# A change to a kernel

A Trainium2 kernel in Tile. Each change is traced through the code before it is run; then its result is given, and at the end why.

## The inputs

From the reference program:

~~~python
D_MODEL = 1024
BATCH = 1
SEQ = 1024
DEPTH = 2
N_MIXERS = 2
N_A_LAYERS = (DEPTH + 1) // 2
N_B_LAYERS = DEPTH // 2
NORM_EPS = 1e-5
D_FF = 4 * D_MODEL
N_MOD = 6
S5_WIDTH = D_MODEL
S5_GROUP = 16
S5_GROUPS = S5_WIDTH // S5_GROUP
S5_STATE = 64
S5_CHUNK = 128
S5_DT_MIN = 0.001
S5_DT_MAX = 0.1
M2_D_INNER = 2 * D_MODEL
M2_HEADDIM = 64
M2_HEADS = M2_D_INNER // M2_HEADDIM
M2_GROUPS = 4
M2_HPG = M2_HEADS // M2_GROUPS
M2_STATE = 128
M2_CONV = 4
M2_CHUNK = 128
M2_CONV_DIM = M2_D_INNER + 2 * M2_GROUPS * M2_STATE
M2_IN_DIM = M2_D_INNER + M2_CONV_DIM + M2_HEADS
M2_DT_MIN = 0.001
M2_DT_MAX = 0.1
kernel_name = 'hybrid_s5_ssd_adaln_trunk'
~~~

The reference program's inputs, by name, type and shape:

~~~text
x: float32 [1, 1024, 1024]
c: float32 [1, 1024]
ada_w: float32 [2, 1024, 6144]
ada_b: float32 [2, 6144]
norm_mix_g: float32 [2, 1024]
norm_mlp_g: float32 [2, 1024]
mlp_w1: float32 [2, 1024, 4096]
mlp_w2: float32 [2, 4096, 1024]
s5_w_in: float32 [1, 1024, 1024]
s5_lambda_re: float32 [1, 64, 64]
s5_lambda_im: float32 [1, 64, 64]
s5_log_dt: float32 [1, 64]
s5_b_re: float32 [1, 64, 64, 16]
s5_b_im: float32 [1, 64, 64, 16]
s5_c_re: float32 [1, 64, 16, 64]
s5_c_im: float32 [1, 64, 16, 64]
s5_d: float32 [1, 1024]
s5_w_glu: float32 [1, 1024, 2048]
s5_b_glu: float32 [1, 2048]
m2_w_in: float32 [1, 1024, 5152]
m2_conv_w: float32 [1, 4, 3072]
m2_conv_b: float32 [1, 3072]
m2_dt_bias: float32 [1, 32]
m2_a_log: float32 [1, 32]
m2_d: float32 [1, 32]
m2_norm_g: float32 [1, 2048]
m2_w_out: float32 [1, 2048, 1024]
final_norm_g: float32 [1024]
~~~

## The kernel

This version passes the check below. Parts that the changes do not touch are left out, as marked.

~~~python
import math
import struct
from contextlib import ExitStack
from types import SimpleNamespace
import concourse.bass as bass
import concourse.tile as tile
from concourse import mybir
from concourse.masks import make_identity
from concourse._compat import with_exitstack
F32 = mybir.dt.float32
F32R = mybir.dt.float32r
I32 = mybir.dt.int32
AF = mybir.ActivationFunctionType
ALU = mybir.AluOpType
PSUM = bass.MemoryType.PSUM
DRAM = bass.MemoryType.DRAM
P = 128
D = 1024
L = 1024
HT = 512
KT = D // P
EARLY = 5
DOWN = "b11", "t3", "t2", "b22", "t1", "t4", "b21"
UPS = 14
EPS = 1e-5
MAGIC = 12582912.0
TWO_PI = 6.283185
C_ADAB = 0
C_GMIX = 96
C_GMLP = 112
C_GFIN = 128
C_BGLU = 136
C_CONVW = 152
C_CONVB = 248
C_D = 272
C_NG = 288
C_N = 304
def bits(v):
    return struct.unpack("I", struct.pack("f", v))[0]
def unbits(v):
    return struct.unpack("f", struct.pack("I", v))[0]
def half_of(half):
    return slice(half * HT, half * HT + HT)
def blk(i, n=P):
    return slice(i * n, i * n + n)
def psum(K):
    K.turn += 1
    i = K.turn % (6 if K.wide else 4)
    if i >= 4:
        return K.pw.tile([P, 512], F32, tag="pw", name="pd")
    return (K.ps if i < 2 or not K.psb else K.psb).tile([P, 512], F32, tag="ps", name="pd")
def psw(K):
    return K.pw.tile([P, 512], F32, tag="pw", name="pm")
def tmp(K, name):
    return K.tmp.tile([P, 512], F32, tag="t", bufs=6, name=name)
def split(K, hi, lo, src):
    K.nc.scalar.copy(hi, src)
    K.nc.vector.tensor_tensor(lo, src, hi.bitcast(F32), op=ALU.subtract)
def unit(K, src, n=1024):
    return unit_of(K, unit_raw(K, src, n), n)
def unit_raw(K, src, n=1024):
    raw = K.raw.tile([P, 1024], F32, tag="raw", name="raw")[:, 0:n]
    K.nc.sync.dma_start(raw, src)
    return raw
def unit_of(K, raw, n=1024):
    K.wturn = (K.wturn + 1) % len(K.wring)
    wt = K.wring[K.wturn]
    hi = wt.tile([P, 1024], F32R, tag="whi", name="whi")[:, 0:n]
    lo = wt.tile([P, 1024], F32R, tag="wlo", name="wlo")[:, 0:n]
    split(K, hi, lo, raw)
    return hi, lo
def unit_ring(K, *pools):
    K.wring, K.wturn = list(pools), -1
def mm3(K, ps, terms, start=True, stop=True, more=False):
    n = len(terms)
    for i, (wh, wl, xh, xl) in enumerate(terms):
        K.nc.tensor.matmul(ps, wh, xh, start=start and i == 0, stop=False, skip_group_check=more)
        K.nc.tensor.matmul(ps, wh, xl, start=False, stop=False, skip_group_check=more)
        K.nc.tensor.matmul(ps, wl, xh, start=False, stop=stop and i == n - 1, skip_group_check=more)
def project(K, u, h, half, p=None, ks=range(KT)):
    p = p or psum(K)
    wh, wl = u
    terms = [(wh[:, blk(k)], wl[:, blk(k)], *h[k][half]) for k in ks]
    mm3(K, p, terms, ks[0] == 0, ks[-1] == KT - 1)
    return p
def rsqrt(K, y, v):
    V = K.nc.vector
    n = v.shape[1]
    i = K.tmp.tile([P, n], I32, tag="rsi", name="rsi")
    t = K.tmp.tile([P, n], F32, tag="rst", name="rst")
    V.tensor_scalar(i, v.bitcast(I32), 1, None, op0=ALU.logical_shift_right)
# ... lines 92 to 95 left out
        V.tensor_tensor(t, t, v, op=ALU.mult)
        V.scalar_tensor_tensor(y, t, 1.5, yy, op0=ALU.add, op1=ALU.mult)
        yy = y
def pss(K):
    return K.pss.tile([P, 512], F32, tag="pss", name="pn")
def spread(K, y, bank=pss):
    pb = bank(K)
    for j in range(4):
        K.nc.tensor.matmul(pb[:, blk(j)], y[:, j:j + 1].to_broadcast([P, P]), K.ident, start=True, stop=True)
    return pb
def rstd_half(K, xs, bank=pss, between=lambda: None):
    nc = K.nc
    ss = tmp(K, "ss")
    for k, xa in enumerate(xs):
        if k == 0:
            nc.scalar.activation(ss, xa, AF.Square)
        else:
            sq = tmp(K, "sq")
            nc.scalar.activation(sq, xa, AF.Square)
# ... lines 115 to 118 left out
    v = K.tmp.tile([P, 4], F32, tag="rsv", name="rsv")
    nc.vector.tensor_scalar(v, pt[:, 0:4], 1.0 / D, EPS, op0=ALU.mult, op1=ALU.add)
    y = K.tmp.tile([P, 4], F32, tag="rsy", name="rsy")
    rsqrt(K, y, v)
    between()
    return spread(K, y, bank)
def rstd_first(K, x, load):
    nc = K.nc
# ... lines 127 to 134 left out
    v = K.tmp.tile([P, 8], F32, tag="rfv", name="rfv")
    nc.vector.tensor_scalar(v, pt[:, 0:8], 1.0 / D, EPS, op0=ALU.mult, op1=ALU.add)
    y = K.tmp.tile([P, 8], F32, tag="rfy", name="rfy")
    rsqrt(K, y, v)
    return [spread(K, y[:, f * 4:f * 4 + 4], psw) for f in range(2)]
def norm_steps(K, x, half, each, bank, order):
    nc = K.nc
    ss = K.br.tile([P, HT], F32, tag="ss", name="ss", bufs=1)
    for n, k in enumerate(order):
        if n == 0:
            nc.scalar.activation(ss, x[k][half], AF.Square)
        else:
            sq = tmp(K, "sq")
            nc.scalar.activation(sq, x[k][half], AF.Square)
            nc.vector.tensor_tensor(ss, ss, sq, op=ALU.add)
        yield
    yield
    pt = bank(K)
    for j in range(4):
        nc.tensor.matmul(pt[:, j:j + 1], ss[:, blk(j)], K.ones, start=True, stop=True)
    v = K.tmp.tile([P, 4], F32, tag="rsv", name="rsv")
    nc.vector.tensor_scalar(v, pt[:, 0:4], 1.0 / D, EPS, op0=ALU.mult, op1=ALU.add)
    y = K.tmp.tile([P, 4], F32, tag="rsy", name="rsy")
    rsqrt(K, y, v)
    for _ in range(4):
        yield
    pb = spread(K, y, bank)
    yield
    for k in order:
        each(k, pb)
        yield
def norm_tile(K, x, h, pb, G, sh):
    t = tmp(K, "nt")
    K.nc.vector.scalar_tensor_tensor(t, x, G, pb, op0=ALU.mult, op1=ALU.mult)
    shift_split(K, t, h, sh)
def shift_split(K, t, h, sh):
    hi, lo = h
    K.nc.scalar.activation(hi, t, AF.Identity, bias=sh)
    K.nc.vector.scalar_tensor_tensor(lo, t, sh, hi.bitcast(F32), op0=ALU.add, op1=ALU.subtract)
def h_tile(K, k, half, s, dtype=F32R):
    nm = f"h{k}{half}{'hl'[s]}"
    return K.hp.tile([P, HT], dtype, tag=nm, name=nm)
def h_half(K, h, half):
    for k in range(KT):
        h[k][half] = (h_tile(K, k, half, 0), h_tile(K, k, half, 1))
def h_new():
    return [[None, None] for _ in range(KT)]
def x_tiles(pool, order=range(KT)):
    x = h_new()
    for k in order:
        for f in range(2):
            x[k][f] = pool.tile([P, HT], F32, tag=f"x{k}{f}", name=f"x{k}{f}")
    return x
def x_load(K, x, src, ks=range(KT)):
    for k in ks:
        for f in range(2):
            K.nc.sync.dma_start(x[k][f], src[k, :, half_of(f)])
def together(main, other, ratio):
    for _ in main:
        for _ in range(ratio):
            next(other, None)
def drain(gen):
    for _ in gen:
        pass
def mod_rows(K, pool, c):
    nc = K.nc
    t = K.raw.tile([P, 1024], F32, tag="raw", name="craw")
    nc.sync.dma_start(t, c.to_broadcast([P, D]))
    K.cond = pool.tile([P, D], F32, name="cond")
    nc.scalar.activation(K.cond, t, AF.Tanh, scale=0.5)
    nc.vector.scalar_tensor_tensor(K.cond, K.cond, 1.0, t, op0=ALU.add, op1=ALU.mult)
def mod_setup(K):
    nc = K.nc
    cc, tc = K.tmp.tile([P, 8], F32, tag="cc", name="cc"), K.tmp.tile([P, 8], F32, tag="ct", name="ct")
    nc.sync.dma_start(cc, K.io.ccol)
    nc.scalar.activation(tc, cc, AF.Tanh, scale=0.5)
    K.condc = K.const.tile([P, 8], F32, name="condc")
    nc.vector.scalar_tensor_tensor(K.condc, tc, 1.0, cc, op0=ALU.add, op1=ALU.mult)
    K.mod = K.const.tile([P, 96], F32, name="mod")
    K.G = K.const.tile([P, 32], F32, name="G")
def mod_block(K, ada, i, j):
    nc = K.nc
    o = i * 48 + j * 8
    acc = K.tmp.tile([P, 8], F32, tag="macc", name="macc")
# ... lines 219 to 226 left out
    if j in (1, 4):
        s = i * 2 + (j == 4)
        g0 = (C_GMLP if j == 4 else C_GMIX) + i * 8
        nc.vector.scalar_tensor_tensor(
            K.G[:, s * 8:s * 8 + 8], m, 1.0, K.cst[:, g0:g0 + 8], op0=ALU.add, op1=ALU.mult
        )
    yield
def mod_dot(K, w, acc):
    pool, bufs = (K.adap, K.nada) if K.adap else (K.raw, 4)
    r = pool.tile([P, 1024], F32, tag="ada" if K.adap else "raw", name="ada", bufs=bufs)
    K.nc.sync.dma_start(r, w)
    K.nc.vector.scalar_tensor_tensor(r, r, 1.0, K.cond, op0=ALU.mult, op1=ALU.mult, accum_out=acc)
def columns(K, rows, n):
    nc = K.nc
    row = K.wt.tile([P, 1024], F32, tag="whi", name="row")
    for f, r in enumerate(rows):
        nc.scalar.copy(row[0:1, half_of(f)], r[0:1])
    pt = pss(K)
    for j in range(n):
        nc.tensor.matmul(pt[:, j:j + 1], row[0:1, blk(j)], K.ones[0:1], start=True, stop=True)
    return pt
def mod_shift(K, w):
    nc = K.nc
    rows = [psum(K), psum(K)]
    for k in range(KT):
        r = K.adap.tile([P, 1024], F32, tag="ada", name="ada", bufs=K.nada)
        nc.sync.dma_start(r, w[k])
        for f in range(2):
            nc.tensor.matmul(
                rows[f][0:1], K.condc[:, k:k + 1], r[:, half_of(f)], start=k == 0, stop=k == KT - 1
            )
        yield
    pt = columns(K, rows, 8)
    nc.vector.scalar_tensor_tensor(
        K.mod[:, 0:8], pt[:, 0:8], 0.5, K.cst[:, C_ADAB:C_ADAB + 8], op0=ALU.mult, op1=ALU.add
    )
def mod_gate(K, ada, k):
    V = K.nc.vector
    acc = K.tmp.tile([P, 1], F32, tag="mac1", name="mac1")
    mod_dot(K, ada[0, 16 + k], acc)
    m = K.mod[:, 16 + k:17 + k]
    V.scalar_tensor_tensor(m, acc, 0.5, K.cst[:, C_ADAB + 16 + k:C_ADAB + 17 + k], op0=ALU.mult, op1=ALU.add)
    V.tensor_scalar(K.g1h[:, k:k + 1], m, 0.5, None, op0=ALU.mult)
def mods(K, ada, i, js):
    for j in js:
        yield from mod_block(K, ada, i, j)
def modv(K, i, j):
    return K.mod[:, i * 48 + j * 8:i * 48 + j * 8 + 8]
def up_save(K, x, half, save):
    for k in range(KT):
        K.nc.gpsimd.dma_start(save[k, :, half_of(half)], x[k][half])
def up_first(K, x, G, sh, save):
    nc, V = K.nc, K.nc.vector
    h = h_new()
    h_half(K, h, 0)
    up_save(K, x, 0, save)
    pb = rstd_half(K, [x[k][0] for k in range(KT)])
    for k in range(KT):
        t, (hi, lo) = x[k][0], h[k][0]
        V.scalar_tensor_tensor(t, t, G[:, k:k + 1], pb, op0=ALU.mult, op1=ALU.mult)
        nc.scalar.activation(hi, t, AF.Identity, bias=sh[:, k:k + 1])
        V.scalar_tensor_tensor(lo, t, sh[:, k:k + 1], hi.bitcast(F32), op0=ALU.add, op1=ALU.subtract)
    return SimpleNamespace(b11=[h[k][0] for k in range(4)], b21=[h[4 + k][0] for k in range(4)])
def up_second(K, pan, pool, x, G, sh, save):
    nc, V = K.nc, K.nc.vector
    def panel(nm):
        return [
            tuple(pool.tile([P, HT], F32R, tag=f"{nm}{j}{s}", name=f"{nm}{j}{s}") for s in "hl") for j in range(4)
        ]
    pan.b22 = [(h_tile(K, 4 + j, 1, 0), h_tile(K, 4 + j, 1, 1)) for j in range(4)]
    pan.t1 = [(h_tile(K, j, 1, 0), h_tile(K, j, 1, 1)) for j in range(4)]
    pan.t4, pan.t3, pan.t2 = panel("t4"), panel("t3"), panel("t2")
    up_save(K, x, 1, save)
    dsh = K.tmp.tile([P, 4], F32, tag="dsh", name="dsh")
    V.tensor_tensor(dsh, sh[:, 4:8], sh[:, 0:4], op=ALU.subtract)
    pb = rstd_half(K, [x[k][1] for k in range(KT)])
    for _ in range(4):
        yield
    for j in range(4):
        t11, t12, t21, t22 = x[j][0], x[j][1], x[4 + j][0], x[4 + j][1]
        for k in (j, 4 + j):
            V.scalar_tensor_tensor(x[k][1], x[k][1], G[:, k:k + 1], pb, op0=ALU.mult, op1=ALU.mult)
        V.tensor_tensor(t11, t12, t11, op=ALU.subtract)
        t2 = tmp(K, "t2")
        V.scalar_tensor_tensor(t2, t22, sh[:, 4 + j:5 + j], t11, op0=ALU.add, op1=ALU.subtract)
        split(K, *pan.t2[j], t2)
        V.scalar_tensor_tensor(t21, t21, sh[:, 4 + j:5 + j], t2, op0=ALU.add, op1=ALU.subtract)
        yield
    for j in range(4):
        t12, t22 = x[j][1], x[4 + j][1]
        V.scalar_tensor_tensor(t12, t22, dsh[:, j:j + 1], t12, op0=ALU.add, op1=ALU.subtract)
        split(K, *pan.t3[j], t12)
        if j % 2:
            yield
    for j in range(4):
        split(K, *pan.t1[j], x[j][0])
    yield
    for j in range(4):
        split(K, *pan.t4[j], x[4 + j][0])
    yield
    for j in range(4):
        shift_split(K, x[4 + j][1], pan.b22[j], sh[:, 4 + j:5 + j])
    yield
    yield
def of_pair(m):
    i = m // 2 * 4 + m % 2
    return i, i + 2
class Up:
    def __init__(self, K, w1, bscr, sscr, cscr):
        self.K, self.w1, self.bscr, self.sscr, self.cscr = K, w1, bscr, sscr, cscr
    def bank(self, m):
        K = self.K
        return (K.ps if m % 4 < 2 else K.psb).tile([P, 512], F32, tag="ps", name="px")
    def second_bank(self):
        return self.K.pw.tile([P, 512], F32, tag="pw", name="pv")
    def product(self, p, u, o, panel, start):
        w = [a[:, o:o + HT] for a in u]
        mm3(self.K, p, [(w[0][:, blk(j)], w[1][:, blk(j)], *panel[j]) for j in range(4)], start, more=True)
    def held(self, p, name, to=None):
        t = tmp(self.K, name)
        if to is None:
            self.K.nc.scalar.copy(t, p)
        else:
            self.K.nc.vector.tensor_tensor(t, to, p, op=ALU.add)
        return t
    def act(self, t, p=None, on_act=False):
        nc = self.K.nc
        if p is not None:
            nc.vector.tensor_tensor(t, t, p, op=ALU.add)
        if on_act:
            nc.scalar.activation(t, t, AF.Relu)
            nc.scalar.activation(t, t, AF.Square)
        else:
            nc.vector.scalar_tensor_tensor(t, t, 0.0, t, op0=ALU.max, op1=ALU.mult)
        return t
    def put(self, nm, m, t):
        self.K.nc.gpsimd.dma_start(self.bscr[DOWN.index(nm)][m // 2][m % 2], t)
    def minus(self, nm, m, a, b, to=None):
        t = to if to is not None else self.K.to.tile([P, HT], F32, tag="tt", name="tt", bufs=4)
        self.K.nc.vector.tensor_tensor(t, a, b, op=ALU.subtract)
        self.put(nm, m, t)
        return t
    def early(self, m, pan):
        nc = self.K.nc
        u0 = unit(self.K, self.w1[of_pair(m)[0]])
        X, Z = self.bank(m), self.second_bank()
        self.product(X, u0, 0, pan.b11, True)
        s1 = self.held(X, "s1")
        nc.gpsimd.dma_start(self.sscr[m], s1)
        self.product(Z, u0, HT, pan.b21, True)
        nc.gpsimd.dma_start(self.cscr[m], self.act(self.held(Z, "s1z", s1), None, True))
    def rows(self, m, pool, late):
        K, V, g = self.K, self.K.nc.vector, SimpleNamespace()
        r0, r1 = [unit_raw(K, self.w1[i]) for i in of_pair(m)]
        g.u0 = unit_of(K, r0) if late else None
        a22 = pool.tile([P, 1024], F32R, tag="br", name="a22", bufs=2)
        g.a22 = a22[:, 0:HT], a22[:, HT:]
        split(K, *g.a22, r1[:, HT:])
        V.tensor_tensor(r1[:, HT:], r1[:, 0:HT], r1[:, HT:], op=ALU.add)
        V.tensor_tensor(r1[:, 0:HT], r0[:, 0:HT], r1[:, 0:HT], op=ALU.subtract)
        V.tensor_tensor(r0[:, 0:HT], r1[:, HT:], r0[:, 0:HT], op=ALU.subtract)
        V.tensor_tensor(r0[:, HT:], r0[:, HT:], r0[:, 0:HT], op=ALU.subtract)
        g.u1 = unit_of(K, r0)
        g.u2 = unit_of(K, r1)
        return g
    def pair(self, m, g, pan, ahead):
        K = self.K
        X = self.bank(m)
        if g.u0:
            s = None
            self.product(X, g.u0, 0, pan.b11, True)
            b12 = self.held(X, "s1")
            Z = self.second_bank()
            self.product(Z, g.u0, HT, pan.b21, True)
        else:
            s, b12 = tmp(K, "s"), tmp(K, "b12")
            K.nc.sync.dma_start(s, self.sscr[m])
            K.nc.sync.dma_start(b12, self.cscr[m])
        self.product(X, g.u1, 0, pan.t2, not g.u0)
        s2 = self.held(X, "s2", s)
        W = self.second_bank()
        self.product(W, g.u2, 0, pan.t3, True)
        s7 = self.held(W, "s7", s)
        if g.u0:
            self.act(b12, Z)
        ahead()
        self.product(X, g.u2, HT, pan.t1, False)
        b21 = self.act(s7, X, not g.u0)
        self.put("b21", m, b21)
        self.product(W, g.a22, 0, pan.t4, False)
        b22 = self.act(s2, W, not g.u0)
        self.put("b22", m, b22)
        self.minus("t3", m, b22, b12)
        self.product(X, g.u1, HT, pan.b22, False)
        if s is None:
            b11 = tmp(K, "r")
            K.nc.scalar.activation(b11, X, AF.Relu)
            self.act(b11)
        else:
            b11 = self.act(s, X, True)
        self.put("b11", m, b11)
        t1 = self.minus("t1", m, b12, b11, b12)
        t2 = self.minus("t2", m, b22, t1)
        self.minus("t4", m, b21, t2)
def mlp_down(K, pool, x, bscr, w2, gate, xscr, mid, extra):
    nc, V = K.nc, K.nc.vector
    held = [h_tile(K, p % 8, 0, p // 8, F32) for p in range(16)]
    A11, A12, A21, A22 = range(4)
    def block(s, a, i):
        return w2[s, i, :, a * 256:a * 256 + 256].rearrange("i p c -> p i c")
    def raw_w(q, s, after):
        if q == 0:
            for j in range(2):
                if after is not None:
                    nc.scalar.copy(held[2 * s + j][:, 0:1], after)
                d = held[2 * s + j].rearrange("p (i c) -> p i c", i=2)
                nc.sync.dma_start(d, block(s, A11, slice(2 * j, 2 * j + 2)))
            return None
        raws = []
        for a in ((A21,), (A22,), (A12,), (A21, A22), (A22,), (A12,))[q - 1]:
            t = K.raw.tile([P, 1024], F32, tag="raw", name="raw")
            nc.sync.dma_start(t.rearrange("p (i c) -> p i c", i=4), block(s, a, slice(0, 4)))
            raws.append(t)
        return raws
    def raw_b(q, s):
        if q == 0:
            t = K.raw.tile([P, 1024], F32, tag="raw", name="br")
        else:
            t = (K.wz, pool)[s // 2 % 2].tile([P, 1024], F32, tag="br", name="br", bufs=2)
        t = t.rearrange("p (a t) -> p a t", a=2)
        nc.sync.dma_start(t, bscr[q][s].rearrange("a p t -> p a t"))
        return t
    def split_w(q, s, raw):
        wt = K.wring[(K.wturn + 1) % len(K.wring)]
        hd = held[2 * s:2 * s + 2]
        if q == 4:
            V.tensor_tensor(raw[0], raw[0], raw[1], op=ALU.add)
        if q > 2:
            return unit_of(K, raw[0])
        K.wturn = (K.wturn + 1) % len(K.wring)
        hi = wt.tile([P, 1024], F32R, tag="whi", name="whi")
        lo = wt.tile([P, 1024], F32R, tag="wlo", name="wlo")
        for j in range(2):
            c = half_of(j)
            if q == 1:
                V.tensor_tensor(hd[j], hd[j], raw[0][:, c], op=ALU.subtract)
            elif q == 2:
                V.tensor_tensor(hd[j], raw[0][:, c], hd[j], op=ALU.subtract)
            split(K, hi[:, c], lo[:, c], hd[j])
        return hi, lo
    def split_w3(s, raw):
        for j in range(2):
            c = half_of(j)
            V.tensor_tensor(raw[:, c], raw[:, c], held[2 * s + j], op=ALU.subtract)
    def split_b(s, t):
        b = []
        for j in range(2):
            k = (2 * s + j) % 8
            b.append((h_tile(K, k, 1, 0), h_tile(K, k, 1, 1)))
            split(K, *b[j], t[:, j])
        return b
    steps = [(q, s) for q in range(7) for s in range(8)]
    raws, ready = {}, {}
    def load(n, after=None):
        if n < len(steps):
            raws[n] = raw_w(*steps[n], after), raw_b(*steps[n])
    def prepare(n):
        if n < len(steps):
            q, s = steps[n]
            w, b = raws.pop(n)
            if q == 3:
                split_w3(s, w[0])
            ready[n] = split_w(q, s, w), split_b(s, b)
    def evacuate(q, i, p):
        def add(m, f):
            V.scalar_tensor_tensor(x[m][f], p, gate[:, m:m + 1], x[m][f], op0=ALU.mult, op1=ALU.add)
        a, b = 2 * i, 2 * i + 1
        for m, f in (
            ((a, 1),), ((b, 0), (b, 1)), ((b, 1),), ((a, 0),), ((b, 0), (a, 0)), ((b, 1),), ((a, 1),)
        )[q]:
            add(m, f)
    def banks(q):
        if q in (0, 6):
            return [(K.ps if i < 2 else K.psb).tile([P, HT], F32, tag="ps", name="py") for i in range(4)]
        if q in (1, 3, 5):
            return [psw(K) if i < 3 else pss(K) for i in range(4)]
    for n in range(3):
        load(n)
# ... lines 515 to 517 left out
    X = None
    back = [(k, 1) for k in range(0, KT, 2)] + [(k, f) for k in range(1, KT, 2) for f in range(2)]
    back += [(k, 0) for k in range(0, KT, 2)]
    for n, (q, s) in enumerate(steps):
        if q == 6 and s == 4:
            break
        (wh, wl), b = ready.pop(n)
# ... lines 525 to 531 left out
        if s == 0:
            X = X if q == 4 or q == 2 else banks(q)
            if q == 0:
                first = X
            if q in (2, 4):
                X = first
        for j in range(2):
            for i in range(4):
                c = blk(2 * i + j)
                mm3(
                    K, X[i], [(wh[:, c], wl[:, c], *b[j])],
                    q not in (2, 4) and s == 0 and j == 0, s == 7 and j == 1, more=True,
                )
        if s == 7:
            for i in range(4):
                evacuate(q, i, X[i])
        if q == 4 and s == 7:
            norms = mid(0, lambda K: K.ps.tile([P, 512], F32, tag="ps", name="pn"), range(KT))
# ... lines 550 to 552 left out
        if q == 0:
            extra()
        if q not in (4, 5):
            extra()
    drain(norms)
# ... lines 558 to 561 left out
    for i in range(4):
        next(norms)
    last = [ready.pop(n + s) for s in range(4)]
    for i in range(4):
        for s, ((wh, wl), b) in enumerate(last):
            for j in range(2):
                c = blk(2 * i + j)
                mm3(K, X[i], [(wh[:, c], wl[:, c], *b[j])], False, s == 3 and j == 1, more=True)
        evacuate(6, i, X[i])
        next(norms)
    drain(norms)
def accumulate(K, us, a, f, m, x, gate, to=None):
    p = psum(K)
    wh, wl = us[m // 2]
    o = (m % 2) * 4
    mm3(K, p, [(wh[:, blk(o + k)], wl[:, blk(o + k)], *a[f, k]) for k in range(4)])
    o = (to or x)[m][f]
    K.nc.vector.scalar_tensor_tensor(o, p, gate[:, m:m + 1], x[m][f], op0=ALU.mult, op1=ALU.add)
def exp_acc(K, pool, x, n, minus_one=False):
    V = K.nc.vector
    def T(nm, dt=F32):
        return pool.tile([P, n], dt, tag=f"ea_{nm}{n}", bufs=1, name=f"ea_{nm}")
# ... lines 584 to 586 left out
    V.tensor_scalar(k, xc, 1.4426950408889634, MAGIC, op0=ALU.mult, op1=ALU.add)
    V.tensor_scalar(k, k, MAGIC, None, op0=ALU.subtract)
# ... lines 589 to 591 left out
    V.tensor_scalar(p, r, fact[8], fact[7], op0=ALU.mult, op1=ALU.add)
    for i in range(6, 0, -1):
        V.tensor_tensor(p, p, r, op=ALU.mult)
        V.tensor_scalar(p, p, fact[i], None, op0=ALU.add)
    V.tensor_tensor(p, p, r, op=ALU.mult)
    V.tensor_scalar(k, k, 127.0, None, op0=ALU.add)
    V.tensor_copy(ki, k)
    V.tensor_scalar(ki, ki, 23, None, op0=ALU.logical_shift_left)
    s = ki.bitcast(F32)
    V.tensor_tensor(p, p, s, op=ALU.mult)
    V.tensor_tensor(e, p, s, op=ALU.add)
    if not minus_one:
        return e
    m1 = T("m1")
    V.scalar_tensor_tensor(m1, s, -1.0, p, op0=ALU.add, op1=ALU.add)
    return e, m1
def sines(K, out, t, turn, bias, u):
    V = K.nc.vector
    V.tensor_scalar(u, t, turn, MAGIC, op0=ALU.add, op1=ALU.add)
    V.scalar_tensor_tensor(u, u, MAGIC, t, op0=ALU.subtract, op1=ALU.subtract)
    K.nc.scalar.activation(out, u, AF.Sin, bias=bias, scale=-TWO_PI)
def s5_tables(K, keep, pool, Lm):
    nc, V, S = K.nc, K.nc.vector, SimpleNamespace()
    def T(nm, n=64):
        return pool.tile([P, n], F32, name=nm, tag=nm, bufs=1)
    def KT_(nm, n=64):
        return keep.tile([P, n], F32, name=nm, tag=nm, bufs=1)
# ... lines 619 to 624 left out
        V.tensor_scalar(b, t, TWO_PI, None, op0=ALU.mult)
# ... lines 626 to 633 left out
    V.tensor_tensor(a, re, dt, op=ALU.mult)
    V.tensor_tensor(th, im, dt, op=ALU.mult)
# ... lines 636 to 638 left out
    V.tensor_scalar(k, k, MAGIC, None, op0=ALU.subtract)
# ... lines 640 to 646 left out
    mag = pool.tile([P, 64, 9], F32, name="mag", tag="mag", bufs=1)
# ... lines 648 to 653 left out
    it = pool.tile([P, 132], I32, name="iti", tag="iti", bufs=1)
# ... lines 655 to 657 left out
    ph = pool.tile([P, 64, 9], F32, name="ph", tag="ph", bufs=1)
# ... lines 659 to 665 left out
    for nm in "12":
        r = keep.tile([P, 64, 9], F32, name="R" + nm, tag="R" + nm, bufs=1)
        u = pool.tile([P, 64, 9], F32, name="su", tag="su", bufs=1)
        sines(K, r, ph, *o[nm], u)
        V.tensor_tensor(r, r, mag, op=ALU.mult)
        S.R.append(r)
    S.phi, kk = KT_("phi"), T("phik")
    V.tensor_scalar(kk, rt, 8.0, MAGIC, op0=ALU.mult, op1=ALU.add)
    V.tensor_scalar(kk, kk, MAGIC, None, op0=ALU.subtract)
    V.scalar_tensor_tensor(S.phi, rt, 8.0, kk, op0=ALU.mult, op1=ALU.subtract)
    s2, nr, ni = T("s2"), T("nr"), T("ni")
    nc.scalar.activation(s2, rt, AF.Sin, scale=TWO_PI / 2)
    nc.scalar.activation(ni, rt, AF.Sin, scale=TWO_PI)
    V.tensor_tensor(s2, s2, s2, op=ALU.mult)
    V.tensor_tensor(s2, s2, m1, op=ALU.mult)
    V.scalar_tensor_tensor(nr, s2, -2.0, em1, op0=ALU.mult, op1=ALU.add)
    V.tensor_tensor(ni, ni, m1, op=ALU.mult)
    den, t = T("den"), T("dent")
    V.tensor_tensor(den, re, re, op=ALU.mult)
    V.tensor_tensor(t, im, im, op=ALU.mult)
    V.tensor_tensor(den, den, t, op=ALU.add)
    V.reciprocal(den, den)
    S.q = []
    for x1, y1, op in ((nr, ni, ALU.add), (ni, nr, ALU.subtract)):
        q, t2 = KT_(f"q{len(S.q)}"), T(f"qt{len(S.q)}")
        V.tensor_tensor(q, x1, re, op=ALU.mult)
        V.tensor_tensor(t2, y1, im, op=ALU.mult)
        V.tensor_tensor(q, q, t2, op=op)
        V.tensor_tensor(q, q, den, op=ALU.mult)
        S.q.append(q)
    S.d = KT_("s5d")
    nc.sync.dma_start(S.d[0:16], K.io.s5_d)
    return S
def s5_front(K, S, pool, outp, m):
    nc, V, io = K.nc, K.nc.vector, K.io
    def TT(o, a, b, op):
        V.tensor_tensor(o, a, b, op=op)
    def T(shape, tag, bufs=1):
        return pool.tile(shape, F32, name=tag, tag=tag, bufs=bufs)
    BC = T([P, 4, 8, 16], "BC", 2)
# ... lines 706 to 715 left out
    V.tensor_scalar(Cs, Cs, S.sgn, None, op0=ALU.mult)
    def cplx(out, X, Y1, Y2, qs):
        sh = [P, 4, 16, 8]
        t = T(sh, "ct")
        out = out[:, qs]
        TT(out, X[:, 0, qs].unsqueeze(3).to_broadcast(sh), Y1[:, qs].unsqueeze(2).to_broadcast(sh), ALU.mult)
        TT(t, X[:, 1, qs].unsqueeze(3).to_broadcast(sh), Y2[:, qs].unsqueeze(2).to_broadcast(sh), ALU.mult)
        TT(out, out, t, ALU.add)
    R1, R2 = [r[:, gs, :] for r in S.R]
    G = SimpleNamespace()
    G.ET = outp.tile([P, 8, 16, 8], F32, name="ET", tag="ET", bufs=2)
    G.Fa = outp.tile([P, 8, 16, 8], F32, name="Fa", tag="Fa", bufs=3)
# ... lines 728 to 737 left out
    kp = K.raw.tile([P, 1024], F32, tag="raw", name="kp")[0:16].rearrange("p (t g h) -> p t g h", t=8, g=8)
# ... lines 739 to 757 left out
def s5_back(K, S, G, pool, outp, m):
    nc, V = K.nc, K.nc.vector
    def T(shape, tag, bufs=1):
        return pool.tile(shape, F32, name=tag, tag=tag, bufs=bufs)
    def O(shape, tag, bufs=2):
        return outp.tile(shape, F32, name=tag, tag=tag, bufs=bufs)
    M = T([P, 1024], "M")
# ... lines 765 to 782 left out
    V.tensor_scalar(u, t, MAGIC, None, op0=ALU.add)
    V.scalar_tensor_tensor(u, u, MAGIC, t, op0=ALU.subtract, op1=ALU.subtract)
    nc.scalar.activation(t, u, AF.Abs)
    G.co, G.si = [], []
    for qd in range(2):
# ... lines 788 to 790 left out
        nc.scalar.activation(co, t[:, qs], AF.Sin, scale=-TWO_PI, bias=S.quarter)
        G.co.append(co)
        G.si.append(si)
def s5_uproj(K, h, w):
    nc = K.nc
    ahead = unit(K, w[0])
    for m in range(KT):
        u = ahead
        if m < KT - 1:
            ahead = unit(K, w[m + 1])
        us = K.raw.tile([P, 1024], F32, tag="raw", name="us").rearrange("p (s c) -> p s c", s=8)
        for f in range(2):
# ... lines 803 to 808 left out
def s5_main(K, S, G, outp, m):
    nc, V = K.nc, K.nc.vector
    def TT(o, a, b, op):
        V.tensor_tensor(o, a, b, op=op)
    def quad(t):
        return t.rearrange("p (g c) -> p g c", g=4)
    U = outp.tile([P, 8, 128], F32, tag="U", name="U", bufs=2)
    nc.sync.dma_start(U, K.uscr[m].rearrange("(g h) s c -> (h s) g c", h=16))
    for qd in range(2):
# ... lines 818 to 828 left out
        for g in range(4):
# ... lines 830 to 832 left out
            )
        r1, r2 = qa, qb
        TT(r1, qb, G.co[qd], ALU.mult)
        TT(r2, qb, G.si[qd], ALU.mult)
        py = psw(K)
        for g in range(4):
            gg = qd * 4 + g
            o = py[:, blk(g)]
            later = py[:, g * P + 1:g * P + P]
            nc.tensor.matmul(o, G.M[:, gg].rearrange("p h t -> p (h t)"), U[:, gg, :], start=True, stop=False)
            for F, r in ((G.Fa, r1), (G.Fb, r2)):
                nc.tensor.matmul(
                    later, F[:, gg].rearrange("p h t -> p (h t)"), r[:, g, 0:127], start=False, stop=F is G.Fb
                )
        gy = tmp(K, "gy")
# ... lines 848 to 850 left out
def s5_gather(K, g, m):
    nc, V = K.nc, K.nc.vector
    t = K.raw.tile([P, 1024], F32, tag="raw", name="gfm").rearrange("p (t c) -> p t c", t=8)
    nc.sync.dma_start(t, K.gscr[m].rearrange("g h t c -> (g h) t c"))
    for f in range(2):
        g[m][f] = (h_tile(K, m, f, 0), h_tile(K, m, f, 1))
        hi, lo = [a.rearrange("p (c t) -> p t c", t=8) for a in g[m][f]]
        src = t[:, :, blk(f, 64)]
        nc.scalar.copy(hi, src)
        V.tensor_tensor(lo, src, hi.bitcast(F32), op=ALU.subtract)
def glu_units(K, w, m):
    return [unit(K, w[i]) for i in (m, 8 + m)]
def glu(K, x, src, g, w, us, begun, ada, mid):
    nc, V = K.nc, K.nc.vector
    bg = K.cst[:, C_BGLU:C_BGLU + 16]
    for mg in range(4):
        for i in range(2):
            mod_gate(K, ada, 2 * mg + i)
            x_load(K, x, src, [2 * mg + i])
        for f, i in sorted(((f, i) for i in range(2) for f in range(2)), key=lambda t: t[mg < 3]):
            m = 2 * mg + i
            pv, pg = begun[f] if m == 0 else (None, None)
            ks = range(EARLY if m == 0 else 0, KT)
            pv = project(K, us[2 * i], g, f, pv, ks)
            pg = project(K, us[2 * i + 1], g, f, pg, ks)
# ... lines 876 to 879 left out
            V.tensor_tensor(x[m][f], x[m][f], y, op=ALU.add)
            if mg == 3 and i == 1:
                mid(f)
        if mg == 2:
# ... lines 884 to 887 left out
def ssd_setup(K, keep, pool, h):
    nc, V, S, io = K.nc, K.nc.vector, SimpleNamespace(), K.io
    def TT(o, a, b, op):
        V.tensor_tensor(o, a, b, op=op)
    def T(nm, sh=(P, 256), dt=F32):
        return pool.tile(list(sh), dt, name=nm, tag=nm, bufs=1)
    def KP(nm, sh=(P, 256)):
        return keep.tile(list(sh), F32, name=nm, tag=nm, bufs=1)
# ... lines 896 to 923 left out
    V.tensor_scalar(z, e, 2.0, None, op0=ALU.add)
# ... lines 925 to 933 left out
    V.scalar_tensor_tensor(S.dt, v, 0.0, p, op0=ALU.max, op1=ALU.add)
# ... lines 935 to 954 left out
    TT(S.ddt, S.ddt, S.dt, ALU.mult)
    rows = T("rows")
    nc.scalar.copy(rows, pr[:, 0:256])
    for i in range(2):
        nc.sync.dma_start(K.csr[blk(i), :], rows[:, blk(i)])
    yield S
def ssd_proj(K, pool, h, g):
    nc, V, io = K.nc, K.nc.vector, K.io
    def start(i):
        cr = pool.tile([P, 3 + L], F32, tag="cr", name="cr", bufs=2)
        acc = pool.tile([P, L], F32, tag="cacc", name="cacc", bufs=2)
        V.memset(cr[:, 0:3], 0.0)
        return i, unit(K, io.w_xbc[i]), cr, acc
    def half(t, f):
        i, u, cr, acc = t
        p = project(K, u, h, f)
        nc.scalar.copy(cr[:, 3 + f * HT:3 + f * HT + HT], p)
        nc.scalar.activation(acc[:, half_of(f)], p, AF.Identity, scale=K.cw[:, i, 3:4], bias=K.cb[:, i:i + 1])
    order = [16 + g, 20 + g] + [g * 4 + j for j in range(4)]
    begun = [start(i) for i in order[0:2]] if g == 0 else []
    for t in begun:
        half(t, 0)
    if begun:
        yield
    for n, i in enumerate(order):
        if n < len(begun):
            t = begun[n]
        else:
            t = start(i)
            half(t, 0)
# ... lines 985 to 1005 left out
def ssd_group(K, S, pool, g):
    nc, V = K.nc, K.nc.vector
    dcol = K.cst[:, C_D:C_D + 16]
    def TT(o, a, b, op):
        V.tensor_tensor(o, a, b, op=op)
    def T(nm, sh, bufs=1):
        return pool.tile(sh, F32, name=nm, tag=nm, bufs=bufs)
    prev = None
    for c in range(8):
# ... lines 1015 to 1032 left out
        for r in range(8):
            if r < K.nact:
                nc.scalar.activation(Lm[:, r, :], cb[:, r, :], AF.Relu, bias=S.cs[:, c0 + r:c0 + r + 1], scale=-1.0)
            else:
                V.tensor_scalar(Lm[:, r, :], cb[:, r, :], S.ncs[:, c0 + r:c0 + r + 1], 0.0, op0=ALU.add, op1=ALU.min)
        if K.nact:
# ... lines 1039 to 1048 left out
        py = psw(K)
# ... lines 1050 to 1077 left out
        if c < 7:
# ... lines 1079 to 1081 left out
            if c == 0:
                nc.scalar.copy(new, pst)
            else:
                TT(
                    new.rearrange("p (r q) -> p r q", r=8), prev.rearrange("p (r q) -> p r q", r=8),
# ... lines 1087 to 1091 left out
def ssd_out(K, x, src, gate, x1, mid):
    nc, V = K.nc, K.nc.vector
    ng = K.cst[:, C_NG:C_NG + 16]
    def begin(g):
        if g == 3:
            K.wturn = -1
        us = [unit(K, K.io.w_out[g * 4 + i]) for i in range(4)]
        v = K.tmp.tile([P, 8], F32, tag="ov", name="ov")
        y = K.tmp.tile([P, 8], F32, tag="oy", name="oy")
        V.tensor_scalar(v, K.ssq[:, blk(g, 8)], 1.0 / 512, 4 * EPS, op0=ALU.mult, op1=ALU.add)
        rsqrt(K, y, v)
        return g, us, y, {}
    def rows(t, f):
        g, _, y, _ = t
        pb = spread(K, y[:, f * 4:f * 4 + 4])
        for j in range(4):
            yr = tmp(K, "yr")
            nc.sync.dma_start(yr, K.yscr[g * 4 + j, :, half_of(f)])
            V.scalar_tensor_tensor(yr, yr, ng[:, g * 4 + j:g * 4 + j + 1], pb, op0=ALU.mult, op1=ALU.mult)
            yield j, yr
    def half(t, f, it=None):
        for j, yr in it or rows(t, f):
            t[3][f, j] = (h_tile(K, j, f, 0), h_tile(K, j, f, 1))
            split(K, *t[3][f, j], yr)
    t = begin(0)
    ahead = list(rows(t, 0))
    yield
    half(t, 0, ahead)
    half(t, 1)
    for g in range(4):
        _, us, _, a = t
        for f in range(2):
            for m in range(KT):
                if g == 0 and m == 0:
                    for k in range(KT):
                        nc.sync.dma_start(x[k][f], src[k, :, half_of(f)])
                if m % 2 == 0:
                    yield g, f, m
                accumulate(K, us, a, f, m, x, gate, x1 if g == 3 else None)
            if g == 3:
                mid(f)
            elif f == 0:
                yield g, f, KT
                t = begin(g + 1)
                half(t, 0)
            else:
                half(t, 1)
@with_exitstack
def trunk(ctx: ExitStack, tc: tile.TileContext, io, out):
    nc = tc.nc
    K = SimpleNamespace(nc=nc, tc=tc, io=io, turn=-1, psb=None, wide=False, adap=None, nada=2, nact=7)
    def perm(name, **kw):
        return ctx.enter_context(tc.tile_pool(name=name, **kw))
    K.const = perm("const", bufs=1)
    K.tmp = perm("tmp", bufs=2)
    K.raw = perm("raw", bufs=4)
    K.wt = perm("wt", bufs=2)
    unit_ring(K, K.wt)
    K.pw = perm("pw", bufs=3, space=PSUM)
    K.hp = perm("hp", bufs=1)
    dr = perm("dr", bufs=1, space=DRAM)
    def scr(name, shape):
        return dr.tile(shape, F32, name=name)
    K.uscr = scr("uscr", [8, P, 8, 128])
    K.kscr = [scr(f"kscr{i}", [16, 8, 2048]) for i in range(2)]
    K.gscr = scr("gscr", [8, 8, 16, 8, 128])
    K.csr = scr("csr", [256, P])
    K.xscr = scr("xscr", [24, P, L])
    K.zscr = scr("zscr", [16, P, L])
    K.yscr = scr("yscr", [16, P, L])
    K.rscr = scr("rscr", [8, P, L])
    K.bscr = [[[scr(f"b{i}{q}{s}", [2, P, HT]) for s in range(8)] for q in range(7)] for i in range(2)]
    K.cscr = scr("cscr", [UPS, P, HT])
    K.sscr = scr("sscr", [UPS, P, HT])
    K.hscr = [scr(f"hscr{i}", [8, P, L]) for i in range(2)]
    def right(name, n=1):
        return tc.alloc_tile_pool(name=name, bufs=n, side="right", reuse_waits="tile")
    def banks(name, n):
        return tc.alloc_tile_pool(name=name, bufs=n, space=PSUM, reuse_waits="tile")
    def left(name, n=1):
        return tc.alloc_tile_pool(name=name, bufs=n, reuse_waits="tile")
    def mlp(i, x, xa, up, pan, gate, mid, cond=None, mods=(), gates=()):
        mods, gates = iter(mods), iter(gates)
        K.wz = right("wz" + str(i), 2)
        unit_ring(K, K.wt, K.wt, K.wy, K.wz, K.wz)
        for t in ("whi", "wlo"):
            K.wz.tile([P, 1024], F32R, tag=t, name=t, bufs=2)
        rows = up.rows(0, K.wz, False)
        K.to = right("to" + str(i))
        for m in range(16):
            ahead = []
            up.pair(m, rows, pan, lambda: m < 15 and ahead.append(up.rows(m + 1, K.wz, m + 1 >= UPS)))
            rows = ahead and ahead[0]
            if m >= 4:
                next(gates, None)
        K.to.release()
        K.tp.release()
        xl = left("xl" + str(i))
        x = x_tiles(xl)
        K.br = right("br" + str(i))
        K.adap = K.br if cond else None
        mlp_down(
            K, K.br, x, K.bscr[i], io.w2[i], gate, K.hscr[i], lambda *a: mid(x, *a), lambda: next(mods, None)
        )
        drain(mods)
        K.adap = None
        K.br.release()
        K.wz.release()
        xl.release()
    K.cst = K.const.tile([P, C_N], F32, name="cst")
    nc.sync.dma_start(K.cst, io.cst)
    mod_setup(K)
    K.ident = K.const.tile([P, P], F32, name="ident")
    make_identity(nc, K.ident)
    K.ones = K.const.tile([P, 1], F32, name="ones")
    nc.vector.memset(K.ones, 1.0)
    K.g1h = K.const.tile([P, 8], F32, name="g1h")
    K.bgh = K.const.tile([P, 8], F32, name="bgh")
    nc.vector.tensor_scalar(K.bgh, K.cst[:, C_BGLU + 8:C_BGLU + 16], 0.5, None, op0=ALU.mult)
    conv = K.const.tile([P, 120], F32, name="conv")
    nc.vector.tensor_scalar(conv, K.cst[:, C_CONVW:C_CONVW + 120], 0.5, None, op0=ALU.mult)
    K.cw = conv[:, 0:96].rearrange("p (i t) -> p i t", t=4)
    K.cb = conv[:, 96:120]
    K.ssq = K.const.tile([P, 32], F32, name="ssq")
    K.wide = False
    K.ps, K.pss = banks("ps", 2), banks("pss5", 3)
    keep5 = tc.alloc_tile_pool(name="keep5", bufs=1, reuse_waits="tile")
    xp = right("x0")
    mod_rows(K, xp, io.c)
    x0 = [xp.tile([P, 1024], F32, tag=f"x0{k}", name=f"x0{k}") for k in range(KT)]
    x = [[t[:, half_of(f)] for f in range(2)] for t in x0]
    t5 = right("tab5")
    Lm = t5.tile([P, 3, 64], F32, name="lam", tag="lam", bufs=1)
    nc.sync.dma_start(Lm, io.lam.rearrange("a p g -> p a g"))
    K.adap, K.nada = right("md"), 8
    pb = rstd_first(K, x, lambda k: nc.sync.dma_start(x0[k], io.x[k]))
    shift, scale = mod_shift(K, io.ada0), mod_block(K, io.ada, 0, 1)
    for k in range(KT):
        next(scale)
        if k >= 4:
            next(shift)
    drain(shift)
    h = h_new()
    for f in range(2):
        h_half(K, h, f)
        for k in range(KT):
            nc.vector.scalar_tensor_tensor(x[k][f], x[k][f], K.G[:, k:k + 1], pb[f], op0=ALU.mult, op1=ALU.mult)
        for k in range(KT):
            shift_split(K, x[k][f], h[k][f], K.mod[:, k:k + 1])
    K.adap.release()
    K.adap, K.nada = None, 2
    S = s5_tables(K, keep5, t5, Lm)
    t5.release()
    xp.release()
    gen5 = right("gen5")
    main5 = right("main5")
    g = h_new()
    up = s5_uproj(K, h, io.s5_w_in)
    G = {}
    def front(m):
        if m < 8:
            G[m] = s5_front(K, S, gen5, main5, m)
    def back(m):
        if m < 8:
            s5_back(K, S, G[m], gen5, main5, m)
    next(up)
    next(up)
    z = tmp(K, "kz")[:, 0:448]
    nc.vector.memset(z, 0.0)
    for ks in K.kscr:
        before = ks[:, :, 0:896].rearrange("h s (r x) -> (h s) r x", r=2)
        nc.sync.dma_start(before, z.unsqueeze(1).to_broadcast([P, 2, 448]))
    front(0)
    back(0)
    next(up)
    next(up)
    front(1)
    for m in range(8):
        mn = s5_main(K, S, G[m], main5, m)
        next(mn)
        next(up, None)
        drain(mn)
        back(m + 1)
        front(m + 2)
        next(up, None)
        if m == 6:
            us = glu_units(K, io.s5_w_glu, 0)
    K.pss.release()
    K.psb, K.pss = banks("psb", 2), banks("pss", 1)
# ... lines 1281 to 1285 left out
    K.wy, K.wx = left("wy"), left("wx0", 2)
    unit_ring(K, K.wt, K.wt, K.wx, K.wx, K.wy)
    K.wturn = 1
# ... lines 1289 to 1293 left out
    K.wide = True
# ... lines 1295 to 1297 left out
    def entry(i, x, G, sh):
        up = Up(K, io.w1[i], K.bscr[i], K.sscr, K.cscr)
        def mid(f):
            if f == 0:
                up.pan = up_first(K, x, G, sh, K.hscr[i])
            else:
                K.wx.release()
                K.tp = left("tp" + str(i))
                unit_ring(K, K.wt, K.wt, K.wy)
                m = 0
                for _ in up_second(K, up.pan, K.tp, x, G, sh, K.hscr[i]):
                    up.early(m, up.pan)
                    m += 1
                assert m == UPS
        return up, mid
    up, mid = entry(0, x, K.G[:, 8:16], modv(K, 0, 3))
    for _ in glu(K, x, io.x, g, io.s5_w_glu, us, begun, io.ada, mid):
        for _ in range(6):
# ... lines 1316 to 1320 left out
    h1 = h_new()
    def mid(x, f, bank, order):
        G, sh = K.G[:, 16:24], modv(K, 1, 0)
        def each(k, pb):
            h1[k][f] = (h_tile(K, k, f, 0), h_tile(K, k, f, 1))
            norm_tile(K, x[k][f], h1[k][f], pb, G[:, k:k + 1], sh[:, k:k + 1])
            nc.gpsimd.dma_start(K.rscr[k, :, half_of(f)], x[k][f])
        return norm_steps(K, x, f, each, bank, order)
    mlp(0, x, xa, up, up.pan, modv(K, 0, 5), mid, True, mod1, gate0)
    cond.release()
    K.wx = left("wx1", 2)
    unit_ring(K, K.wt, K.wt, K.wx, K.wx, K.wy)
    K.wide = False
    h = h1
    keep1 = right("keep1")
    cp = right("conv")
    pr = ssd_proj(K, cp, h, 0)
    t1 = right("tab1")
    setup = ssd_setup(K, keep1, t1, h)
    next(pr)
    next(setup)
    for _ in range(4):
        next(pr)
    S = next(setup)
    for _ in range(8):
        next(pr)
    drain(setup)
    t1.release()
    sp = right("ssd")
    def upto(pr, n):
        for left in pr:
            if left <= n:
                return
# ... lines 1354 to 1358 left out
    h_mix = h
    up, mid = entry(1, x1, K.G[:, 24:32], modv(K, 1, 3))
    outs = ssd_out(K, x, K.rscr, modv(K, 1, 2), x1, mid)
    for gr in range(1, 4):
# ... lines 1363 to 1383 left out
    K.wide = True
# ... lines 1385 to 1388 left out
    xa.release()
    def final(x, f, bank, order):
        def each(k, pb):
            t = tmp(K, "ot")
            gf = K.cst[:, C_GFIN + k:C_GFIN + k + 1]
            nc.vector.scalar_tensor_tensor(t, x[k][f], gf, pb, op0=ALU.mult, op1=ALU.mult)
            nc.sync.dma_start(out[k, :, half_of(f)], t)
        return norm_steps(K, x, f, each, bank, order)
    mlp(1, x1, xa, up, up.pan, modv(K, 1, 5), final)
    for p in (K.wy, K.pss, K.psb, K.ps):
        p.release()
def layout(i):
    import numpy as np
    def units(w):
        m = w.shape[1] // P
        return w.reshape(KT, P, m, P).transpose(2, 1, 0, 3).reshape(m, P, 1024)
    def pairs(w):
        n = w.shape[0] // 512
        return w.reshape(n, 4, P, 4, 2, P).transpose(0, 3, 2, 4, 1, 5).reshape(n, 4, P, 1024)
    def cols(v):
        return v.reshape(-1, P).T
    def both(a):
        return np.concatenate([a, a], axis=0)
    def states(re, im):
        o = np.stack([both(re.transpose(1, 0, 2)), both(im.transpose(1, 0, 2))], 1)
        return o.reshape(P, 2, 8, 8, 16).transpose(2, 0, 1, 3, 4)
# ... lines 1415 to 1421 left out
    a = {
# ... lines 1423 to 1436 left out
        "s5_d": i["s5_d"][0].reshape(64, 16).T,
        "s5_w_in": units(i["s5_w_in"][0]),
        "s5_w_glu": units(i["s5_w_glu"][0]),
        "w1": np.stack([units(w) for w in i["mlp_w1"]]),
        "w2": np.stack([pairs(w) for w in i["mlp_w2"]]),
        "w_z": units(w_in[:, :2048]),
        "w_xbc": units(w_in[:, 2048:5120]),
        "w_dt": w_in[:, 5120:].reshape(KT, P, 32).transpose(1, 0, 2).reshape(P, 256),
        "w_out": pairs(i["m2_w_out"][0]).reshape(16, P, 1024),
# ... lines 1446 to 1449 left out
def kernel(**inputs):
    import numpy as _np
    import concourse.bacc as _bacc
    from concourse.bass_utils import run_bass_kernel_spmd as _run
    nc = _bacc.Bacc("TRN2", target_bir_lowering=False, num_devices=1)
    arrays = layout({k: _np.asarray(v) for k, v in inputs.items()})
    io = SimpleNamespace()
    for name, a in arrays.items():
        setattr(io, name, nc.dram_tensor(f"in_{name}", a.shape, mybir.dt.from_np(a.dtype), kind="ExternalInput").ap())
    out = nc.dram_tensor("out", (KT, P, L), F32, kind="ExternalOutput").ap()
# ... lines 1460 to 1464 left out
~~~

## The check

Each version is built for the chip and then run in the instruction-level simulator with its race detector on. The run must end, and the outputs must be finite and agree with the reference within bounds. A version can fail by a data race, a semaphore race, a deadlock, NaN or inf, wrong values, a read of memory that it has not written, or a refusal by the build. The simulator fills memory that was never written with NaN and refuses most reads of bytes that still belong to an earlier tile. Tile gives a tile its slot at its first write; tiles of one tag take their slots in the order in which the code first writes them, while other ready work may be reordered; a deadlock over slots is found when the kernel is built.

## Change 1, to the kernel above

~~~diff
--- before.py
+++ after.py
@@ -375,9 +375,9 @@
         nc.gpsimd.dma_start(self.sscr[m], s1)
         self.product(Z, u0, HT, pan.b21, True)
         nc.gpsimd.dma_start(self.cscr[m], self.act(self.held(Z, "s1z", s1), None, True))
-    def rows(self, m, pool, late):
-        K, V, g = self.K, self.K.nc.vector, SimpleNamespace()
-        r0, r1 = [unit_raw(K, self.w1[i]) for i in of_pair(m)]
+    def sums(self, m, pool, late):
+        K, V, g = self.K, self.K.nc.vector, SimpleNamespace(m=m)
+        r0, r1 = g.raws = [unit_raw(K, self.w1[i]) for i in of_pair(m)]
         g.u0 = unit_of(K, r0) if late else None
         a22 = pool.tile([P, 1024], F32R, tag="br", name="a22", bufs=2)
         g.a22 = a22[:, 0:HT], a22[:, HT:]
@@ -386,48 +386,54 @@
         V.tensor_tensor(r1[:, 0:HT], r0[:, 0:HT], r1[:, 0:HT], op=ALU.subtract)
         V.tensor_tensor(r0[:, 0:HT], r1[:, HT:], r0[:, 0:HT], op=ALU.subtract)
         V.tensor_tensor(r0[:, HT:], r0[:, HT:], r0[:, 0:HT], op=ALU.subtract)
-        g.u1 = unit_of(K, r0)
-        g.u2 = unit_of(K, r1)
         return g
-    def pair(self, m, g, pan, ahead):
-        K = self.K
-        X = self.bank(m)
+    def units(self, g):
+        g.u1 = unit_of(self.K, g.raws[0])
+        g.u2 = unit_of(self.K, g.raws[1])
+    def begin(self, g, pan):
+        K, m = self.K, g.m
+        g.X = self.bank(m)
         if g.u0:
-            s = None
-            self.product(X, g.u0, 0, pan.b11, True)
-            b12 = self.held(X, "s1")
-            Z = self.second_bank()
+            g.s, Z = None, self.second_bank()
+            self.product(g.X, g.u0, 0, pan.b11, True)
+            g.b12 = self.held(g.X, "s1")
             self.product(Z, g.u0, HT, pan.b21, True)
         else:
-            s, b12 = tmp(K, "s"), tmp(K, "b12")
-            K.nc.sync.dma_start(s, self.sscr[m])
-            K.nc.sync.dma_start(b12, self.cscr[m])
-        self.product(X, g.u1, 0, pan.t2, not g.u0)
-        s2 = self.held(X, "s2", s)
-        W = self.second_bank()
-        self.product(W, g.u2, 0, pan.t3, True)
-        s7 = self.held(W, "s7", s)
+            g.s = tmp(K, "s")
+            K.nc.sync.dma_start(g.s, self.sscr[m])
+        self.product(g.X, g.u1, 0, pan.t2, not g.u0)
+        g.s2 = self.held(g.X, "s2", g.s)
+        g.W = self.second_bank()
+        self.product(g.W, g.u2, 0, pan.t3, True)
+        g.s7 = self.held(g.W, "s7", g.s)
         if g.u0:
-            self.act(b12, Z)
-        ahead()
-        self.product(X, g.u2, HT, pan.t1, False)
-        b21 = self.act(s7, X, not g.u0)
-        self.put("b21", m, b21)
-        self.product(W, g.a22, 0, pan.t4, False)
-        b22 = self.act(s2, W, not g.u0)
-        self.put("b22", m, b22)
-        self.minus("t3", m, b22, b12)
-        self.product(X, g.u1, HT, pan.b22, False)
-        if s is None:
-            b11 = tmp(K, "r")
-            K.nc.scalar.activation(b11, X, AF.Relu)
+            self.act(g.b12, Z)
+    def middle(self, g, pan):
+        K, m = self.K, g.m
+        if not g.u0:
+            g.b12 = self.K.to.tile([P, HT], F32, tag="b12", name="b12", bufs=2)
+            K.nc.sync.dma_start(g.b12, self.cscr[m])
+        self.product(g.X, g.u2, HT, pan.t1, False)
+        g.b21 = self.act(g.s7, g.X, not g.u0)
+        self.put("b21", m, g.b21)
+        self.product(g.W, g.a22, 0, pan.t4, False)
+        g.b22 = self.act(g.s2, g.W, not g.u0)
+        self.put("b22", m, g.b22)
+        self.minus("t3", m, g.b22, g.b12)
+    def last(self, g, pan):
+        self.product(g.X, g.u1, HT, pan.b22, False)
+    def finish(self, g):
+        K, m = self.K, g.m
+        if g.s is None:
+            b11 = K.to.tile([P, HT], F32, tag="b12", name="r", bufs=2)
+            K.nc.scalar.activation(b11, g.X, AF.Relu)
             self.act(b11)
         else:
-            b11 = self.act(s, X, True)
+            b11 = self.act(g.s, g.X, True)
         self.put("b11", m, b11)
-        t1 = self.minus("t1", m, b12, b11, b12)
-        t2 = self.minus("t2", m, b22, t1)
-        self.minus("t4", m, b21, t2)
+        t1 = self.minus("t1", m, g.b12, b11, g.b12)
+        t2 = self.minus("t2", m, g.b22, t1)
+        self.minus("t4", m, g.b21, t2)
 def mlp_down(K, pool, x, bscr, w2, gate, xscr, mid, extra):
     nc, V = K.nc, K.nc.vector
     held = [h_tile(K, p % 8, 0, p // 8, F32) for p in range(16)]
@@ -1176,14 +1182,24 @@
         unit_ring(K, K.wt, K.wt, K.wy, K.wz, K.wz)
         for t in ("whi", "wlo"):
             K.wz.tile([P, 1024], F32R, tag=t, name=t, bufs=2)
-        rows = up.rows(0, K.wz, False)
+        now, done = up.sums(0, K.wz, False), None
+        up.units(now)
         K.to = right("to" + str(i))
-        for m in range(16):
-            ahead = []
-            up.pair(m, rows, pan, lambda: m < 15 and ahead.append(up.rows(m + 1, K.wz, m + 1 >= UPS)))
-            rows = ahead and ahead[0]
+        for m in range(17):
+            ahead = up.sums(m + 1, K.wz, m + 1 >= UPS) if m < 15 else None
+            if now:
+                up.begin(now, pan)
+            if done:
+                up.last(done, pan)
+            if ahead:
+                up.units(ahead)
+            if done:
+                up.finish(done)
+            if now:
+                up.middle(now, pan)
             if m >= 4:
                 next(gates, None)
+            now, done = ahead, now
         K.to.release()
         K.tp.release()
         xl = left("xl" + str(i))
~~~

### Trace

1. The diff, in order.
 - `rows` becomes `sums(m, pool, late)`. It loads two raw tiles (tag "raw", 4 bufs), makes `u0` if late, writes `a22` (wz, tag "br", 2 bufs) and keeps `g.raws`.
 - `units(g)` makes `u1` and `u2` from the unit ring.
 - `begin` takes the X bank, W, Z if late, and tmp tag "t" tiles (`s` or `s1`, then `s2`, `s7`).
 - `middle` loads `b12` for early m into the `to` pool, new tag "b12", bufs 2, and does the t1 and t4 products, b21, b22 and t3.
 - `last` does `X += u1*b22`. `finish` does b11, t1, t2, t4, with late `r` under tag "b12".
 - The loop runs 17 trips and overlaps pair m with the tail of pair m-1.

2. Trips.
 - Before the loop: sums(0), units(0).
 - Trip 0: sums(1), begin(0), units(1), middle(0).
 - Trip 7: sums(8), begin(7), last(6), units(8), finish(6), middle(7).
 - Trip 15: no ahead, begin(15), last(14), finish(14), middle(15).
 - Trip 16: `now` is None and `done` is 15, so last(15), finish(15).
 - Every pair gets its four stages once, in order, since `now, done = ahead, now`.

3. Arithmetic per pair, early. Old order on X: t2 (start), read for s2, add t1, read for b21, add b22, read for b11. New order: begin writes t2 and reads, middle adds t1 and reads, last adds b22, finish reads. It is the same chain. W gets t3, is read for s7, gets t4, is read for b22; all unchanged. `minus("t3", m, g.b22, g.b12)` reads b12 before `minus("t1", ..., g.b12)` overwrites it in place. For late pairs `act(g.b12, Z)` still precedes middle. The values agree.

4. Do the raws survive until `units`? `r0, r1 = g.raws = [...]` binds the same two tiles. The in-place sums end inside `sums`, and nothing writes them afterwards. `u0` is split from r0 before the line that overwrites `r0[:, 0:HT]`, as before. Two raw tiles are held from sums to units in one trip; nothing that frees them needs a raw slot. Closed.

5. PSUM banks. X(m) uses `K.ps` for m%4<2, else `K.psb`, two slots each. X(m) and X(m-1) are live together: X(4) returns to the slot of X(0), whose last read is finish(0) in trip 1. W(m) ends in middle(m), before begin(m+1); late trips hold Z and W, 2 of 3 `pw` slots. Does interleaving clear accumulation bits? The Trainium skill's PSUM page says a starting matmul clears the whole bank over the written quadrants. Each tile here is [P,512] fp32, one whole bank, so X(m) starting cannot touch X(m-1). Closed by the tile shape.

6. Tag "t", 6 slots. begin(m) first writes three tiles: s, s2, s7 (late: s1, s2, s7). s2 becomes b22, read by t2 in finish(m); s7 becomes b21, read by t4 in finish(m). So three are held until finish(m), which comes in trip m+1 after begin(m+1). The peak is 3+3=6, exactly `bufs=6`. Do finish or middle need a seventh? b12 and r were moved to `K.to`, and minus uses "tt". begin(m+2) waits for finish(m), traced a trip earlier. No cycle; this explains the new tag.

7. Tag "b12", 2 slots. b12(m) is written in middle(m) and freed after finish(m), before middle(m+1). r(14) and r(15) come after b12(13) is finished. Tag "tt": t3(m-1), t2(m-1), t4(m-1) precede or neighbour t3(m); each is freed by its store or by t4's read, none of which waits on a "tt" tile later than t4, and t2 and t4 need two of four. Closed.

8. Tag "br": a22(m+1) is written in trip m and reuses a22(m-1), last read by middle(m-1) in the previous trip. Closed.

9. Unit ring: wt, wt, wy, wz, wz, five slots. Early units have indices 2m and 2m+1. units(m+1) takes 2m+2 and 2m+3, five ring places after 2m-3 and 2m-2, the latter u1(m-1). Its last read is last(m-1), placed directly before `up.units(ahead)`. Good for early trips.

10. Late units: u0(14)=28, u1(14)=29, u2(14)=30, u0(15)=31, u1(15)=32, u2(15)=33. u0(14) reuses 23=u2(11), done. 29 and 30 reuse 24 and 25, pair 12; last(12) precedes units(14). u0(15) reuses 26=u1(13) in wt, but sums(15) is the first call in trip 14, and last(13) is traced later in that trip. Can this lock?

11. Following that suspicion: the copy into u0(15) must wait for the matmuls of last(13). Those need middle(13)'s reads, b22's panel, u1(13), and at most begin(14) ahead of them on the PE. begin(14) needs u0, u1, u2 of 14 and ScalarE copies for `held`. If the blocked u0(15) copy were fixed ahead of `held(X, "s1")` on ScalarE, and begin(14) ahead of last(13) on the PE, a cycle would close. Slots are given at first write, though, and other ready work may pass a write that lacks its slot. `held` of pair 14 uses tag "t", not "whi", so no tag order ties them. The wt predecessor, index 30, is already written. begin(14)'s t slots come from finish(12) in trip 13. Hence nothing on the path to last(13) depends on u0(15); the copy is merely late. 32 reuses u2(13), ended by middle(13), and 33 reuses u0(14), ended by begin(14). No deadlock follows.

12. Space: `to` grows from 8 to 12 KiB.
 - Printed occupants in the up phase: raw 16, wt 16, hp 64, wy 8, tp 48, wz 16+8, to 12 KiB, and cond 4 KiB for mlp 0, together 196608 bytes.
 - tmp: 12288 for "t", plus 13 small tags of two 32-byte slots, 832. const: 1216+32+384+128+512+32+32+32+480+128=2976.
 - Total 212704 against about 212,800: about 100 bytes spare. This takes xa as released before mlp 0, in lines left out; with its 32 KiB the older version would already exceed the limit. Hidden small tags could use the margin, but the printed lines fit.

13. DRAM: cscr is now loaded in middle rather than at the pair's start, later than its write in `early`. The `bscr` stores still precede mlp_down in the code. Dependencies through DRAM tiles are tracked. Legality: no new operand kind; b12 is an SBUF tile fed by a sync DMA, and `r` is a ScalarE output from PSUM.

14. Gates: `next(gates, None)` runs 13 times (m=4..16) instead of 12. gate0 is in left-out lines. The extra step has a default and comes before `K.to.release()`, so at most one more step of the same generator runs.

15. Weighing: no certain fault was found. The riskiest accesses are the u0(15) write into u1(13)'s slot, closed by the independence of last(13) from u0(15), and the 4 KiB growth, closed by the sum with little room. The "t" budget fits at exactly six. The forecast is a pass, with a slot deadlock or a space refusal as the remaining risks.

Verdict before the run: it passes the check (chance of passing: 77 in 100).

### Result

The version passed the check. It also gave the right result on a Trainium2 chip.

## Why change 1 passed

A near version deadlocked:

~~~text
DeadlockException: Deadlock detected!
Tile r_6466 (needed by I-6467, InstActivation from kernel.py::429) is waiting for a slot of tag 't' of pool 'tmp' (bufs=6); all of that tag's slots are held by s1_6285, s1_6409, s2_6311, s2_6435, s7_6326, s7_6450.
Tile py_6637 (needed by I-6645, InstMatmult from kernel.py::77) is waiting for a slot of tag 'ps' of pool 'psb' (bufs=2); all of that tag's slots are held by px_6271, px_6395.
Tile h01h_6734 (needed by I-6736, InstTensorCopy from kernel.py::57) is waiting for a slot of tag 'h01h' (without tag= or offset=, a tile's tag is its name) of pool 'hp' (bufs=1); all of that tag's slots are held by h01h_6593.
[cut]
~~~

From that version to this one:

~~~diff
--- before.py
+++ after.py
@@ -426,5 +426,5 @@
         K, m = self.K, g.m
         if g.s is None:
-            b11 = tmp(K, "r")
+            b11 = K.to.tile([P, HT], F32, tag="b12", name="r", bufs=2)
             K.nc.scalar.activation(b11, g.X, AF.Relu)
             self.act(b11)
~~~

The weakest place is the tag "t" of pool `tmp`, with six slots. `begin(15)` stands before `finish(14)`, so two late pairs hold `s1`, `s2` and `s7` each: six tiles. `finish(14)` frees its three only after `t1`, `t2` and `t4`, and `t1` needs `b11`. Were `b11` a seventh "t" tile, its slot could come only from tiles that wait for it.

The near version does this with `b11 = tmp(K, "r")`. Its message lists `s1_6285, s1_6409, s2_6311, s2_6435, s7_6326, s7_6450` as the six holders and `r_6466` as the waiter. The waits for `px_6271, px_6395` and `h01h_6593` are likely consequences.

Here `b11 = K.to.tile([P, HT], F32, tag="b12", name="r", bufs=2)` takes its slot from `K.to`. The last early `b12`, of pair 13, is finished in trip 14, while `r` of pair 14 is written in trip 15, so both slots come free without `r`.

The kernel before the change also had `tmp(K, "r")`, but its code finished each pair before the next began: one pair used at most four of the six slots, and its `r` came before the next pair's tiles in the tag's order. The rule is the check's statement on slots, and the message shows it. The chip run was right too.

The trace in hindsight. The forecast was right, and by the real cause. Step 6 decided it: three "t" tiles per pair, two pairs overlapping, a peak of six, and `r` moved to `K.to`. Step 7 closed the tag that `r` moved to.



Step 12 rested on left-out lines (when `xa` is released before the first `mlp`, possible small tags), and step 14 on the hidden `gate0`. The pass settles that the build found space and that the thirteenth `next(gates, None)` did no harm; the margin itself is not confirmed. Step 11's doubt over the ring slot of `u0` of pair 15 is settled: no deadlock was found.

To carry over. When a loop is overlapped so that a new stage begins before the old one finishes, count per tag what both iterations hold at the overlap, including the branch taken only in the last trips, and check that the finishing stage needs no further slot of a tag that the two fill.
